# A change to a kernel

A Trainium2 kernel in Tile. Each change is traced through the code before it is run; then its result is given, and at the end why.

## The inputs

From the reference program:

~~~python
D_MODEL = 1024
BATCH = 1
SEQ = 1024
DEPTH = 1
GRID_W = 64
HEAD_DIM = 64
N_HEADS_DIL = 8
N_HEADS_NA = 8
WIDTH_DIL = N_HEADS_DIL * HEAD_DIM
WIDTH_NA = N_HEADS_NA * HEAD_DIM
DIL_PATTERNS = ((128, 1), (512, 4), (2048, 16))
QUERY_BLOCK = 64
NA_ROWS_MAX = 8
NA_COLS = 16
T5_BUCKETS = 32
T5_MAX_DISTANCE = 1024
D_FF = 2816
CONV_WIDTH = 3
RMS_EPS = 1e-6
IN_SPLITS = (WIDTH_DIL, WIDTH_DIL, WIDTH_DIL, WIDTH_NA, WIDTH_NA, WIDTH_NA, D_MODEL, D_MODEL)
IN_COLS = sum(IN_SPLITS)
kernel_name = "hybrid_dilated_neighbourhood_gated_encoder"
_drawn_inputs = setup_inputs
def setup_inputs(seed: int = 0) -> dict:
    key = jax.random.key(seed)
    ks = jax.random.split(key, 20)
    f32 = jnp.float32
    nrm = lambda k, shape, s: (jax.random.normal(k, shape, f32) * s)
    return {
        "x": nrm(ks[0], (BATCH, SEQ, D_MODEL), 1.0),
        "c": nrm(ks[1], (BATCH, D_MODEL), 1.0),
        "w_ada": nrm(ks[2], (DEPTH, D_MODEL, 6 * D_MODEL), D_MODEL ** -0.5),
        "b_ada": nrm(ks[3], (DEPTH, 6 * D_MODEL), 0.02),
        "g_mix": 1.0 + nrm(ks[4], (DEPTH, D_MODEL), 0.02),
        "w_in": nrm(ks[5], (DEPTH, D_MODEL, IN_COLS), D_MODEL ** -0.5),
        "rel_bias": nrm(ks[6], (T5_BUCKETS, N_HEADS_DIL), 0.5),
        "na_rpb": nrm(ks[7], (DEPTH, N_HEADS_NA, 2 * NA_ROWS_MAX - 1, 2 * NA_COLS - 1), 0.5),
        "w_branch_dil": nrm(ks[8], (DEPTH, WIDTH_DIL, D_MODEL), WIDTH_DIL ** -0.5),
        "w_branch_na": nrm(ks[9], (DEPTH, WIDTH_NA, D_MODEL), WIDTH_NA ** -0.5),
        "w_out": nrm(ks[10], (DEPTH, D_MODEL, D_MODEL), D_MODEL ** -0.5),
        "g_ffn": 1.0 + nrm(ks[11], (DEPTH, D_MODEL), 0.02),
        "w_up": nrm(ks[12], (DEPTH, D_MODEL, 2 * D_FF), D_MODEL ** -0.5),
        "conv_w": nrm(ks[13], (DEPTH, CONV_WIDTH, 2 * D_FF), CONV_WIDTH ** -0.5),
        "conv_b": nrm(ks[14], (DEPTH, 2 * D_FF), 0.01),
        "w_down": nrm(ks[15], (DEPTH, D_FF, D_MODEL), D_FF ** -0.5),
        "g_final": 1.0 + nrm(ks[16], (D_MODEL,), 0.02),
    }
def setup_inputs(seed=0):
    import zlib
    import numpy as np
    out = dict(_drawn_inputs(seed))
    spreads = {}
    factors = {'g_mix': 8.0, 'g_ffn': 4.053, 'conv_b': 21.502, 'g_final': 8.289}
    for name, (base, spread) in spreads.items():
        noise = np.random.default_rng([zlib.crc32(name.encode()), seed]).standard_normal(out[name].shape)
        drawn = base * np.exp(spread * noise) if base else spread * noise
        out[name] = __import__('jax').numpy.asarray(drawn.astype(out[name].dtype))
    for name, factor in factors.items():
        out[name] = (out[name] * factor).astype(out[name].dtype)
    return out
~~~

## The kernel

This version passes the check below. Parts that the changes do not touch are left out, as marked.

~~~python
import contextlib
import math
import numpy as np
import concourse.bass as bass
from concourse import mybir
FT = mybir.dt.float32
FR = mybir.dt.float32r
AF = mybir.ActivationFunctionType
OP = mybir.AluOpType
PSUM = bass.MemoryType.PSUM
DRAM = bass.MemoryType.DRAM
S = 1024
D = 1024
KT = 8
FF = 22
EPS = 1e-6
NEG = -1e30
BIG = 3.0e38
G = 3
NA_T0 = (0, 2, 6, 10)
NA_NC = (6, 8, 8, 6)
def hybrid_encoder(tc, xT, c, w_ada, small, w_in, p1_bias, p23_bias, na_bias, ln2_mult, ident, w_br, w_out,
                   w_up, w_down, out):
    nc = tc.nc
    act, dve, pool, pe, sp = nc.scalar, nc.vector, nc.gpsimd, nc.tensor, nc.sync
    const = tc.alloc_tile_pool(name="const", bufs=1)
    wpool = tc.alloc_tile_pool(name="w", bufs=2)
    dram = tc.alloc_tile_pool(name="scr", bufs=1, space=DRAM)
    def f(ap):
        return ap.bitcast(FT)
    idt = const.tile([128, 128], FT, name="idt")
    sp.dma_start(idt, ident)
    sm = const.tile([128, 248], FT, name="sm")
    cs = const.tile([128, KT], FT, name="cs")
    sp.dma_start(cs, c)
    ones = const.tile([128, 1], FT, name="ones")
    dve.memset(ones, 1.0)
    ada = const.tile([128, 48], FT, name="ada")
    am1 = const.tile([128, KT], FT, name="am1")
    am2 = const.tile([128, KT], FT, name="am2")
    b_ada, g_mix, g_ffn, g_fin = sm[:, 0:48], sm[:, 48:56], sm[:, 56:64], sm[:, 64:72]
    conv = sm[:, 72:248].rearrange("p (j m) -> p j m", j=4)
    def split(raw, hi, lo, lo_eng):
        act.activation(hi, raw, AF.Copy)
        lo_eng.tensor_tensor(lo, raw, f(hi), OP.subtract)
    def w_load(src):
        raw = wpool.tile([128, KT, 128], FT, name="wraw")
        sp.dma_start(raw, src)
        return raw
    def w_split(raw, lo_eng):
        hi = wpool.tile([128, KT, 128], FR, name="whi")
        lo = wpool.tile([128, KT, 128], FR, name="wlo")
        split(raw, hi, lo, lo_eng)
        return hi, lo
    def weights(src, lo_eng):
        return w_split(w_load(src), lo_eng)
    def product(psum, w, moving, k0=0, n=KT):
        whi, wlo = w
        for k in range(n):
            mhi, mlo = moving(k)
            pe.matmul(psum, whi[:, k0 + k], mhi, start=k == 0, stop=False)
            pe.matmul(psum, whi[:, k0 + k], mlo, start=False, stop=False)
            pe.matmul(psum, wlo[:, k0 + k], mhi, start=False, stop=k == n - 1)
    halves = [slice(0, 512), slice(512, 1024)]
    hpool = tc.alloc_tile_pool(name="h", bufs=1, side="right")
    h = {}
    ps_g = tc.alloc_tile_pool(name="psg", bufs=2, space=PSUM)
    qkpool = tc.alloc_tile_pool(name="qk", bufs=3)
    def add_sums(pcol, sq, first):
        for t in range(4):
            pe.matmul(pcol[:, t:t + 1], sq[:, t * 128:(t + 1) * 128], ones, start=first and t == 0, stop=not first and t == 3,
                      skip_group_check=True)
    def rstd_of(pcol, n):
        r = wpool.tile([128, KT], FT, name="rs", bufs=2)
        dve.tensor_scalar(r[:, :n], pcol[:, :n], 1.0 / D, EPS, OP.mult, OP.add)
        act.activation(r[:, :n], r[:, :n], AF.Sqrt)
        dve.reciprocal(r[:, :n], r[:, :n])
        return r
    def bcast(r, psum_pool, tag, n=4):
        pb = psum_pool.tile([128, 512], FT, name="pbc", tag=tag)
        for t in range(n):
            pe.transpose(pb[:, t * 128:(t + 1) * 128], r[:, t:t + 1].to_broadcast([128, 128]), idt)
        return pb
    def h_tile(dtype=FR):
        return hpool.tile([128, 512], dtype, name="h", bufs=32)
    def ada_load(j):
        wt = []
        for t in range(KT):
            wt.append(work.tile([128, 512], FT, name="wada", bufs=14))
            sp.dma_start(wt[t], w_ada[j][:, t])
        return wt
    def ada_sums(j, parts):
        pa = ps_s.tile([128, 4], FT, name="pada", bufs=1)
        for i, (w, col) in enumerate(parts):
            for m in range(4):
                pe.matmul(pa[:, m:m + 1], w[:, m * 128:(m + 1) * 128], col, start=i + m == 0,
                          stop=i == len(parts) - 1 and m == 3, skip_group_check=True)
        dve.tensor_tensor(ada[:, 4 * j:4 * j + 4], pa, b_ada[:, 4 * j:4 * j + 4], OP.add)
    def ada_rows(wt, ts, acc=None):
        for t in ts:
            if acc is None:
                acc = wt[t]
                dve.tensor_scalar(acc, acc, cs[:, t:t + 1], None, OP.mult)
            else:
                dve.scalar_tensor_tensor(acc, wt[t], cs[:, t:t + 1], acc, OP.mult, OP.add)
    def ada_rows_pool(wt):
        for t in range(3):
            act.activation(wt[t], wt[t], AF.Copy, scale=cs[:, t:t + 1])
            if t:
                pool.tensor_tensor(wt[0], wt[0], wt[t], OP.add)
    def ada_join(wt):
        dve.tensor_tensor(wt[3], wt[3], wt[0], OP.add)
    def ada_chunk(j, wt):
        ada_rows(wt, range(KT))
        ada_sums(j, [(wt[0], ones)])
    def x_load(hf):
        x = []
        for k in range(KT):
            x.append(work.tile([128, 512], FT, name="xl", bufs=1) if hf + k == KT else h_tile(FT))
            sp.dma_start(x[k], xT[k][:, halves[hf]])
        return x
    def squares(x, eng):
        accs = [work.tile([128, 512], FT, name="sq", bufs=2) for _ in range(2)]
        for k in range(KT):
            acc = accs[k // 4]
            sq = work.tile([128, 512], FT, name="mt", bufs=4) if k % 4 else acc
            act.activation(sq, x[k], AF.Square)
            if k % 4:
                eng[k // 4].tensor_tensor(acc, acc, sq, OP.add)
        pcol = ps_s.tile([128, KT], FT, name="pcol")
        add_sums(pcol, accs[0], True)
        add_sums(pcol, accs[1], False)
        return pcol
    def norm_bcast(pcol):
        pb = bcast(rstd_of(pcol, 4), ps_s, "pbc")
        bc = work.tile([128, 512], FT, name="mt", bufs=4)
        act.activation(bc, pb, AF.Copy)
        return pb, bc
    def scale_x(x, pb, bc, ks, e):
        for k in ks:
            e.tensor_tensor(x[k], x[k], pb if e is dve else bc, OP.mult)
    def modulate(x, hf, ks, lo_eng):
        for k in ks:
            a, b = am1[:, k:k + 1], ada[:, k:k + 1]
            hi, lo = h[hf, k] = h_tile(), h_tile()
            act.activation(hi, x[k], AF.Identity, bias=b, scale=a)
            t = work.tile([128, 512], FT, name="mt", bufs=4)
            dve.tensor_scalar(t, x[k], a, b, OP.mult, OP.add)
            lo_eng[k % 2].tensor_tensor(lo, t, f(hi), OP.subtract)
    def v_load(br, hv):
        return [w_load(w_in[(8, 20)[br] + 2 * hv + t]) for t in range(2)]
    def v_split(raws):
        hi = work.tile([128, KT, 256], FR, name="vwh")
        lo = work.tile([128, KT, 256], FR, name="vwl")
        for t in range(2):
            cc = slice(t * 128, t * 128 + 128)
            split(raws[t], hi[:, :, cc], lo[:, :, cc], pool)
        return hi, lo
    work = tc.alloc_tile_pool(name="start", bufs=2, reuse_waits="tile")
    ps_s = tc.alloc_tile_pool(name="psst", bufs=1, space=PSUM, reuse_waits="tile")
    sig = work.tile([128, KT], FT, name="sig", bufs=1)
    act.activation(sig, cs, AF.Sigmoid)
    dve.tensor_tensor(cs, cs, sig, OP.mult)
    def am1_part(j):
        ks = slice(4 * j, 4 * j + 4)
        dve.scalar_tensor_tensor(am1[:, ks], ada[:, 8 + 4 * j:12 + 4 * j], 1.0, g_mix[:, ks], OP.add, OP.mult)
    with tc.manual_schedule(engines={e.engine for e in (sp, act, dve, pool, pe)}):
        x = [x_load(0)]
        sp.dma_start(sm, small)
        ada_w = {j: ada_load(j) for j in (2, 0)}
        qk_raw = [w_load(w_in[0]), w_load(w_in[4])]
        ada_w.update({j: ada_load(j) for j in (3, 1)})
        pcol = squares(x[0], (dve, dve))
        ada_rows_pool(ada_w[2])
        ada_rows(ada_w[2], (3, 4))
        pb, bc = norm_bcast(pcol)
        ada_rows(ada_w[2], (5, 6), ada_w[2][3])
        ada_join(ada_w[2])
        ada_rows_pool(ada_w[0])
        scale_x(x[0], pb, bc, range(4), dve)
        scale_x(x[0], pb, bc, range(4, 8), pool)
        ada_sums(2, [(ada_w[2][3], ones), (ada_w[2][7], cs[:, 7:8])])
        am1_part(0)
        ada_rows(ada_w[0], range(3, 7))
        ada_join(ada_w[0])
        ada_rows(ada_w[0], (7,), ada_w[0][3])
        ada_sums(0, [(ada_w[0][3], ones)])
        qk_w = [w_split(r, e) for r, e in zip(qk_raw, (dve, pool))]
        modulate(x[0], 0, range(4), (dve, dve))
        for j in (3, 1):
            ada_rows_pool(ada_w[j])
            ada_rows(ada_w[j], range(3, 7))
            ada_join(ada_w[j])
            ada_sums(j, [(ada_w[j][3], ones), (ada_w[j][7], cs[:, 7:8])])
        am1_part(1)
        modulate(x[0], 0, range(4, 8), (dve, pool))
    with tc.manual_schedule(engines={sp.engine}):
        v_raw = v_load(0, 0)
        x.append(x_load(1))
        v_w = v_split(v_raw)
        pb, bc = norm_bcast(squares(x[1], (dve, pool)))
        scale_x(x[1], pb, bc, range(0, 8, 2), dve)
        scale_x(x[1], pb, bc, range(1, 8, 2), pool)
        modulate(x[1], 1, range(8), (dve, pool))
        ada_w = {j: ada_load(j) for j in (4, 5)}
    def qk_tiles(br, pr, ws=None):
        qt, kt = ((0, 4), (12, 16))[br]
        qs = [qkpool.tile([128, S], FR, name="qs") for _ in range(2)]
        ks = [qkpool.tile([128, S], FR, name="ks") for _ in range(2)]
        kl = qkpool.tile([128, S], FR, name="kl", bufs=2)
        w = ws[0] if ws else weights(w_in[qt + pr], pool)
        for hf, cols in enumerate(halves):
            p = ps_g.tile([128, 512], FT, name="pj")
            product(p, w, lambda k: h[hf, k])
            for i in range(2):
                a, b = slice(64 * i, 64 * i + 64), slice(64 - 64 * i, 128 - 64 * i)
                if br == 0:
                    parts = [(qs[i][:, cols], p)]
                else:
                    qv = qs[i].rearrange("p (c w r t) -> p r w c t", c=4, w=16, r=4)
                    pv = p.rearrange("p (r w c t) -> p r w c t", r=2, w=16, c=4)
                    parts = [(qv[:, cols.start // 256 + r], pv[:, r]) for r in range(2)]
                for d, pp in parts:
                    act.activation(d[a], pp[a], AF.Copy)
                    dve.tensor_tensor(d[b], pp[a], f(d[a]), OP.subtract)
        qb = []
        if br == 0:
            for i in range(2):
                q = qkpool.tile([128, S], FR, name="qb", bufs=2)
                for r in range(4):
                    pool.tensor_scalar(q.rearrange("p (b r j) -> p r b j", b=8, r=4)[:, r],
                                       f(qs[i][:, 256 * r:256 * r + 256]).rearrange("p (b j) -> p b j", b=8), 1.0, None,
                                       OP.mult)
                qb.append(q)
        w = ws[1] if ws else weights(w_in[kt + pr], pool)
        for hf, cols in enumerate(halves):
            p = ps_g.tile([128, 512], FT, name="pj")
            product(p, w, lambda k: h[hf, k])
            for i in range(2):
                a, b = slice(64 * i, 64 * i + 64), slice(64 - 64 * i, 128 - 64 * i)
                act.activation(ks[i][a, cols], p[a], AF.Copy, scale=0.125)
                act.activation(ks[i][b, cols], p[a], AF.Copy, scale=0.125)
                dve.scalar_tensor_tensor(kl[a, cols], p[a], 0.125, f(ks[i][a, cols]), OP.mult, OP.subtract)
        return qs, ks, kl, qb
    va_s = dram.tile([S, 512], FT, name="vas")
    va_b = dram.tile([9, 128, 512], FT, name="vab")
    vb_c = dram.tile([S, 512], FT, name="vbc")
    vb_s = [dram.tile([64 * n, 512], FT, name=f"vb{cb}") for cb, n in enumerate(NA_NC)]
    g_scr = dram.tile([16, 128, S], FT, name="gs")
    o_scr = [dram.tile([4, 128, S], FT, name=n) for n in ("oa", "ob")]
    def va_load(head, work):
        cc = slice(64 * head, 64 * head + 64)
        vr = work.tile([128, 17, 64], FT, name="vr", bufs=1)
        sp.dma_start(vr[:, 0:8], va_s.rearrange("(t p) n -> p t n", p=128)[:, :, cc])
        sp.dma_start(vr[:, 8:15], va_b[1:8].rearrange("j p n -> p j n")[:, :, cc])
        for x_, j in ((15, 0), (16, 8)):
            sp.dma_start(vr[0:64, x_], va_b[j, 0:64, cc])
        return vr
    def va_chunks(cc):
        v4 = va_s.rearrange("(r t) n -> r t n", r=4)[:, :, cc]
        for r in range(4):
            sp.dma_start(va_b[1:8, 32 * r:32 * r + 32, cc], v4[r, 16:240].rearrange("(j p) n -> j p n", p=32))
        for j, t0 in ((0, 0), (8, 240)):
            sp.dma_start(va_b[j, 0:64, cc].rearrange("(r p) n -> r p n", r=4), v4[:, t0:t0 + 16])
    def vb_load(head, work):
        cc = slice(64 * head, 64 * head + 64)
        vr = work.tile([128, 17, 64], FT, name="vr", bufs=1)
        for cb in range(4):
            n = NA_NC[cb]
            sp.dma_start(vr[:16 * n, 4 * cb:4 * cb + 4], vb_s[cb].rearrange("(g p) n -> p g n", g=4)[:, :, cc])
        return vr
    def vb_chunks(cc):
        for cb in range(4):
            t0, n = NA_T0[cb], NA_NC[cb]
            for r in range(4):
                sp.dma_start(vb_s[cb].rearrange("(w r t) n -> r w t n", r=4, t=n)[r, :, :, cc],
                             vb_c[256 * r:256 * r + 256, cc].rearrange("(w t) n -> w t n", t=16)[:, t0:t0 + n])
    qk = qk_tiles(0, 0, qk_w)
    for br in range(2):
        for hv in range(2):
            hi, lo = v_w if br + hv == 0 else v_split(v_load(br, hv))
            for st in range(8):
                p = ps_s.tile([128, 256], FT, name="pv", bufs=3)
                sc = slice(st % 4 * 128, st % 4 * 128 + 128)
                for k in range(KT):
                    hhi, hlo = (t[:, sc] for t in h[st // 4, k])
                    pe.matmul(p, hhi, hi[:, k], start=k == 0, stop=False)
                    pe.matmul(p, hhi, lo[:, k], start=False, stop=False)
                    pe.matmul(p, hlo, hi[:, k], start=False, stop=k == KT - 1)
                vs = work.tile([128, 256], FT, name="vs", bufs=3)
                act.activation(vs, p, AF.Copy)
                sp.dma_start((va_s, vb_c)[br][st * 128:st * 128 + 128, hv * 256:hv * 256 + 256], vs)
            (va_chunks, vb_chunks)[br](slice(hv * 256, hv * 256 + 256))
            for j in range(2):
                jj = 4 + 4 * br + 2 * hv + j
                ada_chunk(jj, ada_w[jj] if jj < 6 else ada_load(jj))
    dve.scalar_tensor_tensor(am2, ada[:, 32:40], 1.0, g_ffn, OP.add, OP.mult)
    work.release()
    ps_s.release()
    ps_a = tc.alloc_tile_pool(name="psa", bufs=2, space=PSUM, reuse_waits="tile")
    def finish_o(po, dst):
        act.activation(dst, po[64:128], AF.Copy)
        dve.tensor_tensor(dst, po[0:64], dst, OP.add)
    def block_chunks(b):
        lo, hi = 32 * b - 16, 32 * b + 16
        if b == 0:
            return ((16, 48), (0, 16)), 192, 192
        if b == 7:
            return ((240, 256), (208, 240)), 0, 192
        return ((lo, hi), (hi, hi + 32)), 64, 256
    def attend_dil(pr, qk, work):
        qs, ks, kl, qb = qk
        u = [work.tile([128, S], FT, name=n) for n in ("u1", "u23")]
        st = work.tile([128, 2, 4, 8], FT, name="st")
        for i in range(2):
            head = 2 * pr + i
            a = slice(64 * i, 64 * i + 64)
            k4 = ks[i].rearrange("p (r t) -> p r t", r=4)
            l4 = kl.rearrange("p (r t) -> p r t", r=4)
            bt = work.tile([128, 768], FT, name="bias", bufs=2)
            sp.dma_start(bt[:, 0:384], p1_bias[head])
            sp.dma_start(bt[:, 384:768], p23_bias[head])
            pool.tensor_tensor(bt[:, 384:768], bt[:, 384:768], lnm, OP.add)
            vr = va_load(head, work)
            vv = work.tile([128, 17, 128], FR, name="vv")
            for m, cs_ in ((128, slice(0, 15)), (64, slice(15, 17))):
                act.activation(vv[:m, cs_, 0:64], vr[:m, cs_], AF.Copy)
                pool.tensor_tensor(vv[:m, cs_, 64:128], vr[:m, cs_], f(vv[:m, cs_, 0:64]), OP.subtract)
            def softmax(d, bias, pp, mi, li):
                dve.tensor_tensor_reduce(pp, d, bias, -1.0, BIG, OP.add, OP.min, mi)
                act.activation(pp, pp, AF.Exp, bias=mi, scale=-1.0, accum_out=li)
            def split_t(pt, m=128, c0=0, c1=512, tt=None):
                th, tl = tt or (work.tile([128, 512], FR, name="th", bufs=3), work.tile([128, 512], FR, name="tl", bufs=3))
                act.activation(th[:m, c0:c1], pt[:m, c0:c1], AF.Copy)
                dve.tensor_tensor(tl[:m, c0:c1], pt[:m, c0:c1], f(th[:m, c0:c1]), OP.subtract)
                return th, tl
            for r in range(4):
                s = ps_a.tile([128, 512], FT, name="S")
                P = work.tile([128, 2, 256], FT, name="P", bufs=5)
                for g in range(2):
                    d = s[:, 256 * g:256 * g + 256]
                    qc = slice(256 * r + 128 * g, 256 * r + 128 * g + 128)
                    kc = slice(256 * r, 256 * r + 256)
                    pe.matmul(d, qs[i][:, qc], ks[i][:, kc], start=True, stop=False)
                    pe.matmul(d, qs[i][a, qc], kl[a, kc], start=False, stop=True)
                    e = 2 * r + g
                    softmax(d, bt[:, 512 - 128 * g:768 - 128 * g], P[:, g], st[:, i, 2, e:e + 1], st[:, i, 3, e:e + 1])
                pt = ps_a.tile([128, 512], FT, name="T")
                for kc in range(2):
                    for g in range(2):
                        pe.transpose(pt[:, 256 * kc + 128 * g:256 * kc + 128 * g + 128],
                                     P[:, g, 128 * kc:128 * kc + 128], idt)
                tt = split_t(pt)
                if r % 2 == 0:
                    po = ps_a.tile([128, 512], FT, name="O")
                for kc in range(2):
                    for x_, t in enumerate(tt):
                        pe.matmul(po[:, 256 * (r % 2):256 * (r % 2) + 256], vv[:, 2 * r + kc],
                                  t[:, 256 * kc:256 * kc + 256], start=kc == 0 and x_ == 0, stop=kc == 1 and x_ == 1)
                if r % 2:
                    dst = u[1][a, 256 * r - 256:256 * r + 256]
                    finish_o(po, dst)
            at = {}
            po = [None, None]
            for n, bs in enumerate(((0, 7), (1, 2), (3, 4), (5, 6))):
                s = ps_a.tile([128, 512], FT, name="S")
                P = work.tile([128, 2, 256], FT, name="P", bufs=5)
                for x_, b in enumerate(bs):
                    chunks, off, w = block_chunks(b)
                    d = s[:, 256 * x_:256 * x_ + w]
                    qc = slice(128 * b, 128 * b + 128)
                    if w == 256:
                        (t0, _), (_, t1) = chunks
                        keys = [(d, slice(t0, t1), 32)]
                    else:
                        keys = [(d[:, c:c + 4 * (t1 - t0)], slice(t0, t1), t1 - t0)
                                for c, (t0, t1) in zip((0, 4 * (chunks[0][1] - chunks[0][0])), chunks)]
                    for dd, ts, t in keys:
                        pe.matmul(dd, qb[i][:, qc], k4[:, :, ts].rearrange("p r (c t) -> p c r t", t=t), start=True,
                                  stop=False)
                        pe.matmul(dd, qb[i][a, qc], l4[a, :, ts].rearrange("p r (c t) -> p c r t", t=t), start=False,
                                  stop=True)
                    softmax(d, bt[:, off:off + w], P[:, x_, :w], st[:, i, 0, b:b + 1], st[:, i, 1, b:b + 1])
                    at[b] = P[:, x_]
                if n == 0:
                    continue
                grp = ((0, 8, 1), (2, 3), (4, 5), (6, 7))[n - 1] if n < 3 else (4, 5, 6, 7)
                for js in ([grp] if n < 3 else [(4, 5), (6, 7)]):
                    pt = ps_a.tile([128, 512], FT, name="T")
                    c0, where = 0, {}
                    for j in js:
                        where[j] = c0
                        for b in (j - 1, j):
                            if 0 <= b < 8:
                                m = 64 if j in (0, 8) else 128
                                o = {(0, 0): 128, (0, 1): 0, (7, 7): 64, (7, 8): 0}.get((b, j), 128 * (j - b))
                                pe.transpose(pt[:m, c0:c0 + 128], at[b][:, o:o + m], idt)
                                c0 += 128
                    if js[0] == 0:
                        tt = split_t(pt, 64, 0, 256)
                        split_t(pt, 128, 256, 512, tt)
                    else:
                        tt = split_t(pt)
                    for j in js:
                        m, ch = (64, 15 + j // 8) if j in (0, 8) else (128, 7 + j)
                        own_b = [b for b in (j - 1, j) if 0 <= b < 8]
                        parts = [own_b] if own_b[0] // 4 == own_b[-1] // 4 else [[own_b[0]], [own_b[1]]]
                        for part in parts:
                            z = part[0] // 4
                            fresh = po[z] is None
                            if fresh:
                                po[z] = ps_a.tile([128, 512], FT, name="O")
# ... lines 413 to 421 left out
        xs = work.tile([128, 2, 2, 8], FT, name="xs")
# ... lines 423 to 425 left out
        fa = work.tile([128, 2, 2, 8], FT, name="fa")
        fb = work.tile([128, 2, 2, 8], FT, name="fb")
        fl = work.tile([128, 2, 8], FT, name="fl")
# ... lines 429 to 438 left out
        fx = work.tile([128, 2, 8], FT, name="fx")
# ... lines 440 to 442 left out
        for g, fac in ((0, fa[:, 0]), (1, fx)):
            for z in range(2):
                fw = work.tile([128, 4, 2, 64], FT, name="P", bufs=5)
                act.activation(fw, fac[:, :, 4 * z:4 * z + 4].rearrange("p i b -> p b i")
                               .rearrange("p b (i o) -> p b i o", o=1).to_broadcast([128, 4, 2, 64]), AF.Copy)
                pt = ps_a.tile([128, 512], FT, name="T")
# ... lines 449 to 457 left out
    def attend_na(pr, qk, work):
        qs, ks, kl, qb = qk
        oT = work.tile([128, S], FT, name="u1")
        for i in range(2):
# ... lines 462 to 464 left out
            st = work.tile([128, 2, 8], FT, name="stb")
            vr = vb_load(head, work)
            vv = work.tile([128, 17, 128], FR, name="vv")
# ... lines 468 to 472 left out
            for cb in range(4):
                t0, n = NA_T0[cb], NA_NC[cb]
                kn = 48 * n
                bt = work.tile([128, 768], FT, name="bias", bufs=2)
                sp.dma_start(bt[:, :2 * kn], na_bias[head][:, col:col + 2 * kn])
                P = work.tile([128, 2, 384], FT, name="P", bufs=5)
                for R in range(2):
                    s = ps_a.tile([128, 512], FT, name="S")
# ... lines 481 to 496 left out
            for pair in ((0, 3), (1, 2)):
                m = 16 * NA_NC[pair[0]]
                t3 = []
                spots = [[(cb, 0, 0), (cb, 1, 0), (cb, 1, 1), (cb, 3, 1)] for cb in pair]
                spots.append([(pair[0], 2, 0), (pair[0], 2, 1), (pair[1], 2, 0), (pair[1], 2, 1)])
                for sp4 in spots:
                    pt = ps_a.tile([128, 512], FT, name="T")
                    for x_, (cb, g, R) in enumerate(sp4):
                        pe.transpose(pt[:m, 128 * x_:128 * x_ + 128], pn[cb][:, R, m * (g - R):m * (g - R) + m], idt)
                    th = work.tile([128, 512], FR, name="th", bufs=3)
                    tl = work.tile([128, 512], FR, name="tl", bufs=3)
                    act.activation(th[:m], pt[:m], AF.Copy)
                    dve.tensor_tensor(tl[:m], pt[:m], f(th[:m]), OP.subtract)
                    t3.append((th, tl))
                po = ps_a.tile([128, 512], FT, name="O")
                for y, cb in enumerate(pair):
# ... lines 513 to 525 left out
    def gate_tile(t, work):
        w = weights(w_in[24 + t], pool)
        for hf, cols in enumerate(halves):
            p = ps_g.tile([128, 512], FT, name="pj")
            product(p, w, lambda k: h[hf, k])
            g = work.tile([128, 512], FT, name="gs")
            act.activation(g, p, AF.Copy)
            sp.dma_start(g_scr[t][:, cols], g)
    with tc.tile_pool(name="at", bufs=2, reuse_waits="tile") as work:
        lnm = work.tile([128, 384], FT, name="lnm", bufs=1)
# ... lines 536 to 546 left out
    ps = tc.alloc_tile_pool(name="ps", bufs=1, space=PSUM, reuse_waits="tile")
    mxpool = tc.alloc_tile_pool(name="mx", bufs=1, side="right", reuse_waits="tile")
    def half_tile(dtype=FT):
        return mxpool.tile([128, 512], dtype, name="x2", bufs=16)
    def load_x(src, hf, m):
        x = half_tile()
        sp.dma_start(x, src[m][:, halves[hf]])
        return x
    x2 = [[load_x(xT, hf, m) for m in range(KT)] for hf in range(2)]
    mpool = tc.alloc_tile_pool(name="mg", bufs=1, side="right", reuse_waits="tile")
    ms = [mpool.tile([128, KT, S], FR, name=n) for n in ("mhi", "mlo")]
    def o_operands(br, tp):
        o = [tp.tile([128, 4, S], FR, name=f"o{br}{n}") for n in ("hi", "lo")]
        for hf in range(2):
            for pr in range(4):
                raw = opool.tile([128, 512], FT, name="oraw", bufs=4)
                sp.dma_start(raw, o_scr[br][pr][:, halves[hf]])
                split(raw, o[0][:, pr, halves[hf]], o[1][:, pr, halves[hf]], dve)
        return o
    opool = tc.alloc_tile_pool(name="o", bufs=1, reuse_waits="tile")
    o = [o_operands(0, opool)]
    with tc.tile_pool(name="gate", bufs=1, reuse_waits="tile") as work:
        o.append(o_operands(1, work))
        for m in range(KT):
            w = weights(w_br[m], pool)
            for hf in range(2):
                sg = []
                for br in range(2):
                    g = work.tile([128, 512], FT, name="g", bufs=4)
                    sp.dma_start(g, g_scr[8 * br + m][:, halves[hf]])
                    act.activation(g, g, AF.Sigmoid)
                    p = ps.tile([128, 512], FT, name="pj", bufs=6)
                    product(p, w, lambda k: [t[:, k, halves[hf]] for t in o[br]], 4 * br, 4)
                    dve.tensor_tensor(g, p, g, OP.mult)
                    sg.append(g)
                dve.tensor_tensor(sg[0], sg[0], sg[1], OP.add)
                split(sg[0], ms[0][:, m, halves[hf]], ms[1][:, m, halves[hf]], dve)
    opool.release()
    def operand(t, hi, lo, lo_eng):
        act.activation(hi, t, AF.Copy)
        lo_eng.tensor_tensor(lo, t, f(hi), OP.subtract)
    STEPS = (("11", "B11"), ("S2", "T2"), ("S1", "T1"), ("S3", "T3"), ("12", "B21"), ("S4", "B22"), ("22", "T4"))
    names = tuple(b for _, b in STEPS)
    def a_operands(raw, n, work, st):
# ... lines 591 to 593 left out
        def pair(src, names, hi, lo):
            split(src, hi, lo, pool)
            for i, name in enumerate(names):
                st[name] = (hi[:, i], lo[:, i])
# ... lines 598 to 600 left out
        hi, lo = (wpool.tile([128, KT, 128], FR, name=t).rearrange("p (a b) m -> p a b m", a=2)[:, :, :n]
# ... lines 602 to 604 left out
        hi, lo = (work.tile([128, 2, n, 128], FR, name=t, bufs=3) for t in ("wsh", "wsl"))
# ... lines 606 to 608 left out
        hi, lo = (work.tile([128, 2, n, 128], FR, name=t, bufs=3) for t in ("wsh", "wsl"))
# ... lines 610 to 614 left out
    def products(st, n, moving, done, seq=range(7)):
        p, c = {}, {}
        def bank(x_):
            p[x_] = ps.tile([128, 512], FT, name="pj", bufs=6)
            return p[x_]
        def tmp(x_):
            c[x_] = wide()
            return c[x_]
# ... lines 623 to 652 left out
    def reserve(tile_pool, tags):
        for name, size, bufs in tags:
            tile_pool.tile([128, size // 4], FT, name=name, bufs=bufs)
    keep = tc.alloc_tile_pool(name="keep", bufs=1, reuse_waits="tile")
    reserve(keep, (("wc", 2048, 5), ("big", 4096, 9)))
    def wide(dtype=FT):
        return keep.tile([128, 512], dtype, name="wc", bufs=5)
    def big(shape, dtype=FT):
        return keep.tile(shape, dtype, name="big", bufs=9)
    movs = {g0: {} for g0 in range(0, 9, G)}
    rest = (9, 10, 20, 21)
    def moved(n, src):
        hi, lo = ((work2 if n in ("B11", "T2", "T1", "T3") else work1).tile(
            [128, 512], FR, name=n + e, bufs=G) for e in "hl")
        operand(src, hi, lo, dve)
        return hi, lo
    def a_load(i):
        ra = big([128, S])
        sp.dma_start(ra, a_scr[i])
        return ra
    def b_operands(g0, mov):
# ... lines 674 to 682 left out
        for n, src in (("B11", 0), ("T2", 1), ("T1", None), ("T3", 0), ("B21", 2), ("B22", 3), ("T4", 2)):
            mov[n] = []
            for k in range(G):
# ... lines 686 to 688 left out
                if n == "T4":
                    dve.tensor_tensor(b21, b21, t2, OP.subtract)
                mov[n].append(moved(n, t1[k] if n == "T1" else b[k][src]))
            yield
    def end_operands(ends):
        ra = [a_load(i) for i in rest]
        yield
        yield
        spots = [(hf, i) for hf in range(2) for i in range(4)]
        for j in range(7):
            for x_, (hf, i) in enumerate(spots):
                if x_ // G == j:
                    ends[hf, i] = moved(names[j], ra[i][:, halves[hf]])
            yield
    def acc(m, hf, src):
        xx = x3[m, hf]
        dve.scalar_tensor_tensor(xx, src, ada[:, 40 + m:41 + m], xx, OP.mult, OP.add)
    jobs = [(g0, q) for g0 in range(0, 9, G) for q in range(4)]
    def down_load(g0, q):
        raw = []
        for i in range(2):
            r = wpool.tile([128, KT, 128], FT, name="wraw").rearrange("p (a b) m -> p a b m", a=2)[:, :, :G]
            sp.dma_start(r, w_down[q + 4 * i].rearrange("p (a b) m -> p a b m", a=2)[:, :, g0:g0 + G])
            raw.append(r)
        return raw
    oppool = tc.alloc_tile_pool(name="ops", bufs=1, reuse_waits="tile")
    ops = {n: [oppool.tile([128, 4, 512], FR, name=n + e) for e in ("hi", "lo")] for n in ("B21", "B11")}
    x_scr = dram.tile([KT, 128, S], FT, name="xs")
    a_scr = dram.tile([FF, 128, S], FT, name="as")
# ... lines 718 to 720 left out
    def shifted(src, b, hi, lo):
        act.activation(hi, src, AF.Identity, bias=b)
        dve.scalar_tensor_tensor(lo, src, b, f(hi), OP.add, OP.subtract)
    def out_tile(hf, m, sqa, scaled):
        cols = halves[hf]
        w = weights(w_out[m], dve)
        p = ps.tile([128, 512], FT, name="pj", bufs=6)
# ... lines 728 to 737 left out
    def up_load(t):
        raw = []
        for i in range(2):
            r = big([128, KT, 128]) if t % 2 else wpool.tile([128, KT, 128], FT, name="wraw")
            sp.dma_start(r, w_up[t + FF * i])
            raw.append(r.rearrange("p (a b) m -> p a b m", a=2))
        return raw
    raw = [big([128, 2, 512]) for _ in range(4)]
# ... lines 746 to 749 left out
    pcol = ps.tile([128, KT], FT, name="pcol")
    add_sums(pcol, sqa, True)
    add_sums(pcol, sq, False)
    bc = bcast(rstd_of(pcol, 4), ps, "pbc")
    for k in range(KT):
        dve.tensor_tensor(m1[k], m1[k], bc, OP.mult)
        hi, lo = ops[("B11", "B21")[k // 4]]
        shifted(m1[k], shift2[:, k:k + 1], hi[:, k % 4], lo[:, k % 4])
    m2 = []
    sqa = wide()
    for m in range(KT - 1):
        m2.append(half_tile())
        out_tile(1, m, sqa, m2[m])
    sts = [{} for _ in range(FF)]
    late_mm = contextlib.ExitStack()
    late_mm.enter_context(tc.manual_schedule(engines={pe.engine}))
    m2.append(half_tile())
    sq = out_tile(1, KT - 1, sqa, m2[KT - 1])
    mpool.release()
    oppool2 = tc.alloc_tile_pool(name="ops2", bufs=1, side="right", reuse_waits="tile")
    for n in ("T2", "T1", "T3"):
        ops[n] = [oppool2.tile([128, 4, 512], FR, name=n + e) for e in ("hi", "lo")]
    late = {n: [] for n in ("B22", "T4")}
    with tc.tile_pool(name="up", bufs=2, reuse_waits="tile") as work:
        def conv_in(y, t, hf, src):
            act.activation(y[:, halves[hf]], src, AF.Identity, bias=conv[:, 3, t:t + 1], scale=conv[:, 1, t:t + 1])
        def conv_taps(y, t, ph):
            w0, w2 = conv[:, 0, t:t + 1], conv[:, 2, t:t + 1]
            def tap(dst, src, wt):
                dve.scalar_tensor_tensor(y[:, dst], src, wt, y[:, dst], OP.mult, OP.add)
            tap(slice(256, 768), ph[0], w0)
            tap(slice(768, 1024), ph[1][:, 0:256], w0)
            tap(slice(1, 256), ph[1][:, 256:511], w0)
            tap(slice(0, 256), ph[0][:, 256:512], w2)
            tap(slice(256, 768), ph[1], w2)
            tap(slice(768, 1023), ph[0][:, 1:256], w2)
# ... lines 786 to 811 left out
        def advance(g):
            for j in g:
                if j >= 0:
                    return j
        pcol = ps.tile([128, KT], FT, name="pcol")
# ... lines 817 to 819 left out
        advance(gens[0])
        bc = bcast(rstd_of(pcol, 4), ps, "pbc")
        advance(gens[1])
        advance(gens[0])
# ... lines 824 to 826 left out
        def t_scale(k):
            for i in (k, 4 + k):
                dve.tensor_tensor(m2[i], m2[i], bc, OP.mult)
        def t_diffs(k):
            dve.tensor_tensor(m1[k], m2[k], m1[k], OP.subtract)
            dve.tensor_tensor(t2[k], m2[4 + k], m1[k], OP.subtract)
        def t_split(n, k, src, b):
            shifted(src, b, ops[n][0][:, k], ops[n][1][:, k])
        with tc.manual_schedule(engines={act.engine, dve.engine, pool.engine}):
            for k in range(5):
                if k < 4:
# ... lines 838 to 847 left out
            for k in range(4):
                late["B22"].append((half_tile(FR), half_tile(FR)))
                shifted(m2[4 + k], shift2[:, 4 + k:5 + k], *late["B22"][k])
            for k in range(4):
                late["T4"].append((half_tile(FR), half_tile(FR)))
                operand(m1[4 + k], *late["T4"][k], pool)
        for g in gens:
            advance(g)
        late_mm.close()
        for t in range(FF):
# ... lines 858 to 865 left out
            for j in gens[t] if t < 2 else up_products(t, sts[t]):
# ... lines 867 to 873 left out
                if t == FF - 1 and j == 3:
                    oppool2.release()
                    work2 = tc.alloc_tile_pool(name="down2", bufs=1, side="right", reuse_waits="tile")
# ... lines 877 to 885 left out
    work1 = tc.alloc_tile_pool(name="down", bufs=1, reuse_waits="tile")
# ... lines 887 to 905 left out
    for hf in range(2):
        cols = halves[hf]
        for m in range(KT):
            raw = wpool.tile([128, KT, 128], FT, name="wraw")
            sp.dma_start(raw[:, :4].rearrange("p (a b) m -> p a b m", a=2),
                         w_down[m].rearrange("p (a b) m -> p a b m", a=2)[:, :, 9:11])
            whi = wpool.tile([128, KT, 128], FR, name="whi")
            wlo = wpool.tile([128, KT, 128], FR, name="wlo")
            split(raw[:, :4], whi[:, :4], wlo[:, :4], dve)
            p = ps.tile([128, 512], FT, name="pj", bufs=6)
# ... lines 916 to 927 left out
        pcol = ps.tile([128, KT], FT, name="pcol")
        add_sums(pcol, sqa, True)
        add_sums(pcol, sq, False)
        bc = bcast(rstd_of(pcol, 4), ps, "pbc")
        for m in range(KT):
            xx = x3[m, hf]
            dve.scalar_tensor_tensor(xx, xx, g_fin[:, m:m + 1], bc, OP.mult, OP.mult)
            sp.dma_start(out[m][:, cols], xx)
    for p in (work2, mxpool, work1, keep, ps, dram, wpool, const):
        p.release()
_POS = np.array([4 * t + r for r in range(4) for t in range(256)])
def _bucket(rel):
    n, exact = 16, 8
    a = np.abs(rel)
    af = np.maximum(a, 1).astype(np.float32)
    large = exact + (np.log(af / np.float32(exact)) / np.float32(math.log(1024 / exact))
                     * np.float32(n - exact)).astype(np.int32)
    large = np.minimum(large, n - 1)
    return np.where(rel > 0, n, 0) + np.where(a < exact, a, large)
def _p1_index():
    p = np.arange(128)[:, None]
    def window(u0, u1):
        r, u = np.divmod(np.arange(4 * (u1 - u0)), u1 - u0)
        rel = 4 * (u0 + u - 16 - p % 32) + r - p // 32
        return np.where(np.abs(rel) <= 64, _bucket(rel), 32)
    return np.concatenate([window(32, 48), window(0, 32), window(32, 64), window(16, 32)], axis=1)
def _p23_index():
    p, u = np.arange(128)[:, None], np.arange(384)[None, :]
    dt = u - 128 - p
    near, far = np.abs(dt) <= 64, dt % 4 == 0
    return np.where(near | far, _bucket(4 * dt), 32), np.where(near & far, math.log(2.0), 0.0).astype(np.float32)
def _na_index():
    parts = []
    p = np.arange(128)[:, None]
    for cb in range(4):
        n = NA_NC[cb]
        for R in range(2):
# ... lines 965 to 969 left out
            idx = np.clip(kr - qr + 7, 0, 14) * 31 + np.clip(kc - qc, -15, 15) + 15
            parts.append(np.where(ok, idx, 15 * 31))
    return np.concatenate(parts, axis=1)
def _rows(w):
    k, n = w.shape[0] // 128, w.shape[1] // 128
    return w.reshape(k, 128, n, 128).transpose(2, 1, 0, 3)
def _cols(v):
    return v.reshape(-1, 128).T
# ... lines 978 to 1000 left out
def kernel(**inputs):
# ... lines 1002 to 1007 left out
    args = {k: nc.dram_tensor(k, v.shape, mybir.dt.from_np(v.dtype), kind="ExternalInput").ap()
            for k, v in arrays.items()}
    out = nc.dram_tensor("out", (KT, 128, S), FT, kind="ExternalOutput").ap()
    with tile.TileContext(nc, schedule_with_timeline_sim=True) as tc:
        hybrid_encoder(tc, *args.values(), out)
    r = run_bass_kernel_spmd(nc, [arrays], core_ids=[0])
# ... lines 1014 to 1018 left out
~~~

## The check

Each version is built for the chip and then run in the instruction-level simulator with its race detector on. The run must end, and the outputs must be finite and agree with the reference within bounds. A version can fail by a data race, a semaphore race, a deadlock, NaN or inf, wrong values, a read of memory that it has not written, or a refusal by the build. The simulator fills memory that was never written with NaN and refuses most reads of bytes that still belong to an earlier tile. Tile gives a tile its slot at its first write; tiles of one tag take their slots in the order in which the code first writes them, while other ready work may be reordered; a deadlock over slots is found when the kernel is built.

## Change 1, to the kernel above

~~~diff
--- before.py
+++ after.py
@@ -170,6 +170,8 @@
         ada_w = {j: ada_load(j) for j in (2, 0)}
         qk_raw = [w_load(w_in[0]), w_load(w_in[4])]
         ada_w.update({j: ada_load(j) for j in (3, 1)})
+        v_raw = v_load(0, 0)
+        x.append(x_load(1))
         pcol = squares(x[0], (dve, dve))
         ada_rows_pool(ada_w[2])
         ada_rows(ada_w[2], (3, 4))
@@ -179,30 +181,32 @@
         ada_rows_pool(ada_w[0])
         scale_x(x[0], pb, bc, range(4), dve)
         scale_x(x[0], pb, bc, range(4, 8), pool)
+        ada_rows(ada_w[0], range(3, 7))
         ada_sums(2, [(ada_w[2][3], ones), (ada_w[2][7], cs[:, 7:8])])
         am1_part(0)
-        ada_rows(ada_w[0], range(3, 7))
         ada_join(ada_w[0])
         ada_rows(ada_w[0], (7,), ada_w[0][3])
+        qk_w = [w_split(r, e) for r, e in zip(qk_raw, (dve, pool))]
         ada_sums(0, [(ada_w[0][3], ones)])
-        qk_w = [w_split(r, e) for r, e in zip(qk_raw, (dve, pool))]
-        modulate(x[0], 0, range(4), (dve, dve))
-        for j in (3, 1):
-            ada_rows_pool(ada_w[j])
-            ada_rows(ada_w[j], range(3, 7))
-            ada_join(ada_w[j])
-            ada_sums(j, [(ada_w[j][3], ones), (ada_w[j][7], cs[:, 7:8])])
+        modulate(x[0], 0, range(0, 2), (dve, pool))
+        ada_rows_pool(ada_w[3])
+        ada_rows(ada_w[3], (3, 4))
+        modulate(x[0], 0, range(2, 4), (dve, pool))
+        ada_rows(ada_w[3], (5, 6), ada_w[3][3])
+        ada_join(ada_w[3])
+        ada_rows_pool(ada_w[1])
+        ada_rows(ada_w[1], range(3, 7))
+        ada_sums(3, [(ada_w[3][3], ones), (ada_w[3][7], cs[:, 7:8])])
         am1_part(1)
+        ada_join(ada_w[1])
+        ada_sums(1, [(ada_w[1][3], ones), (ada_w[1][7], cs[:, 7:8])])
         modulate(x[0], 0, range(4, 8), (dve, pool))
-    with tc.manual_schedule(engines={sp.engine}):
-        v_raw = v_load(0, 0)
-        x.append(x_load(1))
-        v_w = v_split(v_raw)
-        pb, bc = norm_bcast(squares(x[1], (dve, pool)))
-        scale_x(x[1], pb, bc, range(0, 8, 2), dve)
-        scale_x(x[1], pb, bc, range(1, 8, 2), pool)
-        modulate(x[1], 1, range(8), (dve, pool))
-        ada_w = {j: ada_load(j) for j in (4, 5)}
+    v_w = v_split(v_raw)
+    pb, bc = norm_bcast(squares(x[1], (dve, pool)))
+    scale_x(x[1], pb, bc, range(0, 8, 2), dve)
+    scale_x(x[1], pb, bc, range(1, 8, 2), pool)
+    modulate(x[1], 1, range(8), (dve, pool))
+    ada_w = {j: ada_load(j) for j in (4, 5)}
     def qk_tiles(br, pr, ws=None):
         qt, kt = ((0, 4), (12, 16))[br]
         qs = [qkpool.tile([128, S], FR, name="qs") for _ in range(2)]
~~~

### Trace

1. The diff, in order.
   - Hunk 1: `v_raw = v_load(0, 0)` (two `wraw` tiles, `bufs=2`) and `x.append(x_load(1))` (seven tiles of tag `h`, `bufs=32`, plus one `xl`) move to the front of the five-engine `manual_schedule`, after the load of `ada_w[1]`.
   - Hunk 2a: `ada_rows(ada_w[0], range(3, 7))` goes ahead of `ada_sums(2, ...)`. The split of `qk_raw` goes ahead of `ada_sums(0, ...)`.
   - Hunk 2b: `modulate(x[0], 0, range(4), (dve, dve))` becomes two calls with `(dve, pool)`, interleaved with the work on `ada_w[3]`. `am1_part(1)` moves ahead of `ada_sums(1, ...)`.
   - Hunk 2c: the second `manual_schedule` (SP only) is removed, and its remaining lines become ordinary scheduled code.

2. Values of the reordered AdaLN sums.
   - For chunk 3, `ada_rows(ada_w[3], (3, 4))` has `acc=None`, so `wt[3]` is scaled and row 4 added. `(5, 6)` then continue with `ada_w[3][3]` as `acc`. `ada_join` adds `wt[0]` (rows 0 to 2), and row 7 enters through `cs[:, 7:8]` in `ada_sums`. All eight rows are counted once.
   - Chunk 0 has rows 0 to 2 from pool, 3 to 6, the join, then row 7 before the `ones` product, which is also complete.
   - `am1_part(1)` reads `ada[:, 12:16]`, which chunk 3 wrote just before. `modulate` for k = 4 to 7 reads `ada[:, 4:8]`, which `ada_sums(1)` writes before it. For k = 0 to 3 it reads `ada[:, 0:4]` and `am1[:, 0:4]`, from chunks 0 and 2.
   - No value changes.

3. Legality of the pool operand in `modulate`. For odd k, `lo_eng[1]` is `pool`, which reads `t` and `f(hi)` and writes `lo`, all in SBUF. The Trainium skill (PSUM) bars GpSimd only from PSUM. The operands are legal.

4. Can `v_raw` get its `wraw` slots? The two slots hold `qk_raw`. They come free when `w_split` has read them on ACT, DVE and pool. That split needs no `h` tile and nothing that SP loads after `qk_raw`, so taken alone this is only a delay on SP.

5. What stands ahead of `v_raw` on SP? `wada` has 14 slots, and the chunks come in the order 2, 0, 3, 1 with eight tiles each, 32 in all. Tile number n needs n - 14 releases.
   - Tile 15, `ada_w[0][6]`, needs one: `ada_w[2][1]` goes after the first pool add.
   - Tile 16 needs two: `ada_w[2][2]` goes next. `qk_raw` is then loaded, so the split can run.
   - Tile 30, `ada_w[1][5]`, needs 16: all of chunks 2 and 0, complete after `ada_sums(0, ...)`.
   - Tile 31, `ada_w[1][6]`, needs the 17th, and tile 32 needs the 18th. These must be tiles of chunk 3.

   SP is in manual order, so `v_raw` and the loads of `x[1]` are behind tile 32.

6. Where does the 17th release come from? The earliest candidate is `ada_w[3][1]`, last read by `pool.tensor_tensor(wt[0], wt[0], wt[t], OP.add)` in `ada_rows_pool(ada_w[3])`. That add needs `act.activation(wt[t], wt[t], AF.Copy, scale=...)` first. The DVE rows of chunk 3 come later still. On ACT, also in manual order, that activation now follows `modulate(x[0], 0, range(0, 2), (dve, pool))`, whose first ACT instruction is `act.activation(hi, x[k], AF.Identity, bias=b, scale=a)`, a first write of an `h` tile.

7. Does that first write wait on SP? Count tag `h` in code order: `x[0]` takes tiles 1 to 8. `x[1]` k = 0 to 6 takes tiles 9 to 15 (k = 7 uses `xl`). `h[0, 0]` hi is tile 16, and `h[0]` runs to tile 31. Capacity is no obstacle, as 31 fits 32. The order is: tiles of one tag are first written in the order in which the code writes them. The writes to `x[1]` now precede those to `h[0, 0]`, so tile 16 gets its slot only after the seven DMAs of `x[1]` have got theirs.

8. Following the chain.
   - ACT: `h[0, 0]` hi waits for the first writes of `x[1]` on SP.
   - SP: these follow `v_raw`, which follows `ada_w[1][6]` and `[7]`.
   - `ada_w[1][6]` waits for a release of a chunk 3 tile.
   - That release needs the ACT scaling of chunk 3, which stands behind `h[0, 0]` hi in ACT's manual order.

   The circle closes: ACT, tag `h`, SP, tag `wada`, ACT. Can another engine break it? DVE stands at `t` and the `lo` subtraction, which reads `f(hi)`, before `ada_rows(ada_w[3], (3, 4))`. Pool's chunk 3 adds need ACT's output. Nothing else frees a `wada` tile.

9. Did the old order have this circle? `x_load(1)` stood after the block, so `h[0, 0]` hi was tile 9 of tag `h`, directly behind the loaded `x[0]`. ACT could pass `modulate`, scale chunk 3 and release tiles for `ada_w[1][6]`. The old text waited on `wada` in the same way but had no edge from tag `h` back to SP. The moved load adds that edge.

10. Remaining places.
    - Tag `h` for the second half: 15 + 16 + 16 = 47 tiles need 15 releases, eight from `x[0]` and seven from `x[1]`. The last `lo` (k = 7) comes after `x[1][6]` is released, so it closes.
    - `mt` with four slots: `bc` is read by `scale_x` before `modulate` takes its tiles. `pada`, `pbc` and `pcol` have one slot each and their readers precede the next writer.
    - `whi` and `wlo` have two slots each, filled by the two `w_split` calls. `v_split` uses `vwh` and `vwl`.
    - Without the second `manual_schedule`, Tile still tracks the data dependencies, so no unordered access follows.

11. Weighing. Values, operands and later capacities hold. The one fault is the slot circle of step 8. It rests on first-write order within a tag and on manual order on SP, ACT and DVE, not on timing. The forecast is a deadlock over slots, reported when the kernel is built. The doubt left is whether the builder would let `h[0, 0]` take one of the free slots ahead of `x[1]`.

Verdict before the run: it deadlocks (chance of passing: 22 in 100).

### Result

The version deadlocked.

~~~text
DeadlockException: Deadlock detected!
Tile wada_174 (needed by I-175, InstDMACopy from kernel.py::90) is waiting for a slot of tag 'wada' (without tag= or offset=, a tile's tag is its name) of pool 'start' (bufs=14); all of that tag's slots are held by wada_146, wada_148, wada_150, wada_152, wada_154, wada_156, wada_158, wada_160, wada_162, wada_164, wada_166, wada_168, wada_170, wada_172.
If the tiles on a line above must be live at the same time, raise bufs= for their tag or give some of them another tag.
  line 1015, in kernel: with tile.TileContext(nc, schedule_with_timeline_sim=True) as tc:
~~~

## Trying a fix

Step 8 found this circle, through the tag order of step 7. The message's `wada_174`, written by `I-175`, fits `ada_w[1][6]`, tile 31; `wada_146` to `wada_160` are chunk 3 and `wada_162` to `wada_172` are `ada_w[1][0]` to `[5]`, the 14 holders.

~~~diff
--- before.py
+++ after.py
@@ -172,5 +172,4 @@
         ada_w.update({j: ada_load(j) for j in (3, 1)})
         v_raw = v_load(0, 0)
-        x.append(x_load(1))
         pcol = squares(x[0], (dve, dve))
         ada_rows_pool(ada_w[2])
@@ -193,4 +192,5 @@
         ada_rows(ada_w[3], (3, 4))
         modulate(x[0], 0, range(2, 4), (dve, pool))
+        x.append(x_load(1))
         ada_rows(ada_w[3], (5, 6), ada_w[3][3])
         ada_join(ada_w[3])
~~~

SP keeps its order, but `h[0, 0]` to `h[0, 3]` become tiles 9 to 16 of tag `h`, ahead of `x[1]` at 17 to 23. ACT can scale chunk 3 and pool can free `ada_w[3][1]` and `[2]`. `h[0, 4]` then waits for `x[1]`, whose loads need only those releases and the finished `qk_raw` split. The count stays 31 of 32. The risk is a second fault behind this one, in the part that lost its manual order. Chance of passing: 82 in 100.

The patched version passed the check.

The pass confirms that the patch cures the fault for the check; it was not run on a chip. "need only those releases" is too narrow: the `x[1]` loads also follow the first writes of `h[0, 3]` in tag order. `h[0, 4]` still waits for SP. By the tag order, moving just `x_load(1)` behind the last `modulate` of `x[0]` would drop that wait; that move was not run. No hunk was tested alone.

## Why change 1 failed

The deciding rule is the one given with the check: tiles of one tag are first written in the order in which the code writes them, even where slots are free. Manual order on SP, ACT and DVE makes the circle rigid. Before the change, `x_load(1)` stood after every `modulate` of `x[0]`, so no write of `h[0, k]` waited for the loads of `x[1]`.

On a chip. The build stops while the instructions are being ordered, so no program exists and nothing reaches a chip.

The trace in hindsight. The forecast was right. Step 8 decided it, on the releases counted in steps 5 and 6 and the tag order of step 7. The result settles the doubt of step 11: free `h` slots did not let `h[0, 0]` overtake `x[1]`. The pass agrees with step 2 on the reordered sums, step 3 on the `(dve, pool)` split and step 10 on the dropped SP-only block, since the patched version keeps all three; none of them was tested alone.

To carry over. When a load moves earlier, within or into a block of manual engine order, number the tiles of its tag again: each later tile of that tag now waits for the load, and so for every slot that the load's queue waits for ahead of it, even while its own tag has free slots.
